# A change to a kernel

A Trainium2 kernel in raw Bass. Each change is traced through the code before it is run; then its result is given, and at the end why.

## The inputs

From the reference program:

~~~python
D_MODEL = 1024
BATCH = 1
SEQ = 1024
DEPTH = 1
RET_HEADS = 4
RET_HEAD_DIM = D_MODEL // 2 // RET_HEADS
RET_WIDTH = RET_HEADS * RET_HEAD_DIM
RET_CHUNK = 128
DN_HEADS = 4
DN_HEAD_DIM = D_MODEL // 2 // DN_HEADS
DN_WIDTH = DN_HEADS * DN_HEAD_DIM
DN_CHUNK = 64
CONV_WIDTH = 4
ROPE_THETA = 10000.0
N_GROUPS = 4
EXPERTS_PER_GROUP = 8
N_EXPERTS = N_GROUPS * EXPERTS_PER_GROUP
TOP_K = 2
D_EXPERT = D_MODEL // 2
N_MOD = 6
NORM_EPS = 1e-6
IN_COLS = 4 * RET_WIDTH + 4 * DN_WIDTH + 2 * DN_HEADS
GRID_W = 64
NA_HEAD_DIM = 64
NA_WIDTH = D_MODEL // 2
NA_HEADS = NA_WIDTH // NA_HEAD_DIM
NA_KH = 8
NA_KW = 16
GLA_HEADS = 4
GLA_VAL_WIDTH = D_MODEL - NA_WIDTH
GLA_DV = GLA_VAL_WIDTH // GLA_HEADS
GLA_DK = GLA_DV // 2
GLA_KEY_WIDTH = GLA_HEADS * GLA_DK
GLA_GATE_RANK = 16
GLA_GATE_NORM = 16.0
GLA_CHUNK = 64
D_MIX = NA_WIDTH + GLA_VAL_WIDTH
D_FF = 4 * D_MODEL
D_IN = sum(IN_SPLITS)
EPS = 1e-6
_drawn_inputs = setup_inputs
def setup_inputs(seed=0):
    out = dict(first_inputs(seed))
    for name, value in second_inputs(seed + 1).items():
        if name != "x":
            out[name + "_2"] = value
    return out
def setup_inputs(seed=0):
    import zlib
    import numpy as np
    out = dict(_drawn_inputs(seed))
    spreads = {}
    factors = {'dn_norm_w': 3.976,
     'norm2_w': 2.831,
     'b_group': 3.707,
     'b_expert': 5.624,
     'final_norm_w': 4.217,
     'ln_mix_g_2': 3.141,
     'na_rpb_2': 143.125,
     'gla_gate_bias_fwd_2': 4.309,
     'gla_gate_bias_bwd_2': 4.503,
     'gla_norm_g_2': 20.675,
     'ln_ff_g_2': 10.845,
     'ln_final_g_2': 21.625}
    for name, (base, spread) in spreads.items():
        noise = np.random.default_rng([zlib.crc32(name.encode()), seed]).standard_normal(out[name].shape)
        drawn = base * np.exp(spread * noise) if base else spread * noise
        out[name] = __import__('jax').numpy.asarray(drawn.astype(out[name].dtype))
    for name, factor in factors.items():
        out[name] = (out[name] * factor).astype(out[name].dtype)
    return out
~~~

## The kernel

This version passes the check below. Parts that the changes do not touch are left out, as marked.

~~~python
from contextlib import ExitStack, contextmanager
import numpy as np
import concourse.bass as bass
from concourse import mybir
F32 = mybir.dt.float32
I32 = mybir.dt.int32
U32 = mybir.dt.uint32
ALU = mybir.AluOpType
ACT = mybir.ActivationFunctionType
AX = mybir.AxisListType
ds = bass.ds
P = 128
T = 1024
D = 1024
NT = T // P
NK = D // P
BANK = 512
NEG = -1.0e30
EPS = 1e-6
RH = 4
DH = 128
RC = 128
DC = 64
GROUPS, PER_GROUP = 4, 8
NE = GROUPS * PER_GROUP
DE = D // 2
BLOCKS = 2 * T // P + NE
ROWS, W = 16, 64
KH, KW = 8, 16
NAH, NAD = 8, 64
DK, DV = 64, 128
DFF = 4 * D
NF = DFF // P
IN1 = 8 * 512 + 8
IN2 = 3 * 512 + 2 * 256 + 2 * 512 + 32
LEVELS = (1, 2, 4, 8, 16, 32)
def shape_constants():
# ... lines 38 to 47 left out
    c["chunk"] = same
    c["before"] = j < i[None, :]
    for b in LEVELS:
        c[f"level{b}"] = (i[None, :] // (2 * b) == j // (2 * b)) & (i[None, :] % (2 * b) >= b) & (j % (2 * b) < b)
# ... lines 52 to 58 left out
    c["token"] = j + P * np.arange(NT)[None, :]
    c["steps"] = np.repeat(P * np.arange(NT)[None, :], P, 0)
    c["inv_freq"] = np.repeat((np.float32(10000.0) ** (-np.arange(0, DH, 2, dtype=np.float32) / np.float32(DH)))[None, :], P, 0)
    q = i % W
# ... lines 63 to 67 left out
class Line:
    def __init__(self, k, name, step=1, credit=0, engine=None):
        self.k, self.step, self.count, self.engine = k, step, credit, engine
        self.sem = k.ctx.enter_context(k.nc.semaphore(name))
        self.name = name
        k.lines.append(self)
    def __call__(self, instruction):
        instruction.then_inc(self.sem, self.step)
        self.count += self.step
        loop = self.k.loop
        assert loop is None or self in loop.per, f"{self.name} is not among the loop's lines"
        return Mark(self, self.count, loop)
class Mark:
    def __init__(self, line, at, loop, ago=0):
        self.line, self.at, self.loop, self.ago = line, at, loop, ago
    def before(self, rounds):
        return Mark(self.line, self.at, self.loop, self.ago + rounds)
    def order(self):
        back = self.ago * self.loop.per[self.line] * self.line.step if self.loop else 0
        return (self.at - back) if self.loop is None or not self.loop.over else self.value()
    def value(self):
        if self.loop is None:
            return self.at
        per = self.loop.per[self.line] * self.line.step
        if self.loop.over:
            return self.at + (self.loop.n - 1) * per
        return self.loop.i * per + (self.at - self.ago * per)
class Rounds:
    def __init__(self, k, n, per):
        self.k, self.n, self.per, self.over = k, n, dict(per), False
    def __enter__(self):
        assert self.k.loop is None
        self.k.loop = self
        self.base = {line: line.count for line in self.per}
        self.fori = self.k.nc.Fori(0, self.n)
        self.i = self.fori.__enter__()
        return self
    def last(self, line, ago=1):
        return Mark(line, self.base[line] + self.per[line] * line.step, self, ago)
    def step(self, line, nth, ago=1):
        return Mark(line, self.base[line] + nth * line.step, self, ago)
    def __exit__(self, *failed):
        self.fori.__exit__(*failed)
        if failed[0] is None:
            made = {line: (line.count - self.base[line]) // line.step for line in self.per}
            assert made == self.per, "steps a round: " + ", ".join(f"{x.name} {n}" for x, n in made.items())
            for line, per in self.per.items():
                line.count = self.base[line] + self.n * per * line.step
            self.over = True
            self.k.loop = None
class Program:
    CREDIT = 256
    def __init__(self, nc, ctx, io, tap=None):
        self.nc, self.ctx, self.io, self.lines, self.loop, self.areas = nc, ctx, io, [], None, 0
        self.tap = tap
        self.v = Line(self, "vector_steps", credit=self.CREDIT, engine=nc.vector)
        self.a = Line(self, "scalar_steps", credit=self.CREDIT, engine=nc.scalar)
        self.p = Line(self, "tensor_steps", credit=self.CREDIT, engine=nc.tensor)
        self.g = Line(self, "gpsimd_steps", credit=self.CREDIT, engine=nc.gpsimd)
        for line in (self.v, self.a, self.p, self.g):
            line.engine.sem_inc(line.sem, self.CREDIT)
        self.slot = [Line(self, f"load_slot{n}", step=16) for n in range(10)]
        self.soft = [Line(self, f"soft_slot{n}", step=16) for n in range(5)]
        self.store = Line(self, "stores", step=16)
        self.passed = ctx.enter_context(nc.semaphore("waits_passed"))
    def area(self, shape, dtype=F32):
        self.areas += 1
        return self.nc.sbuf_tensor(f"area{self.areas}", list(shape), dtype)
    def wait(self, engine, *marks):
        latest = {}
        for m in marks:
            if m.line not in latest or m.order() > latest[m.line].order():
                latest[m.line] = m
        for m in latest.values():
            engine.wait_ge(m.line.sem, m.value())
    @contextmanager
    def only(self, engine, cond, line, steps):
        before = self.now(line)
        with engine.If(cond):
            yield
        assert line.count == before[0].at + steps * line.step
        with engine.Else():
            self.wait(engine, *before)
            engine.sem_inc(line.sem, steps * line.step)
    def settled(self, engine):
        engine.sem_inc(self.passed, 1)
    def now(self, *lines):
        return [Mark(x, x.count, self.loop) for x in lines]
    def meet(self):
        assert self.loop is None
        for engine in (self.nc.sync, self.nc.vector, self.nc.scalar, self.nc.tensor, self.nc.gpsimd):
            for line in self.lines:
                if line.count:
                    engine.wait_ge(line.sem, line.count)
    def rounds(self, n, **per):
        return Rounds(self, n, {self.named(k): c for k, c in per.items() if c})
    def named(self, k):
        lines = {"v": self.v, "a": self.a, "p": self.p, "g": self.g, "store": self.store}
        lines.update({f"s{n}": x for n, x in enumerate(self.slot)})
        lines.update({f"q{n}": x for n, x in enumerate(self.soft)})
        return lines[k]
    def take(self, line, after, chain):
        own = self.now(line) if chain else [m for m in after if m.line is line]
        self.wait(line.engine, *own, *[m for m in after if m.line is not line])
    def V(self, instruction, *args, after=(), chain=True, **kw):
        self.take(self.v, after, chain)
        return self.v(instruction(*args, **kw))
    def A(self, out, in_, func, after=(), chain=True, **kw):
        self.take(self.a, after, chain)
        return self.a(self.nc.scalar.activation(out, in_, func, **kw))
    def G(self, instruction, *args, after=(), **kw):
        self.take(self.g, after, True)
        return self.g(instruction(*args, **kw))
def wide(ap, axis, n):
    shape = list(ap.shape)
    shape.insert(axis, n)
    return ap.unsqueeze(axis).broadcast_to(shape)
def interleave(*streams):
    streams = list(streams)
    while streams:
        streams = [x for x in streams if next(x, x) is not x]
def spread(dram, n, parts=P):
    return bass.AP(dram.tensor, dram.offset, [[0, parts], [1, n]])
def rstd(k, out, total, n, m, eps=EPS):
    v = k.nc.vector
    m = k.V(v.tensor_scalar, out, total, 1.0 / n, eps, ALU.mult, ALU.add, after=[m])
    m = k.V(v.reciprocal, out, out, after=[m])
    return k.A(out, out, ACT.Sqrt, after=[m])
def norm_transpose(k, x, xT, scale, shift, xn_dram=None):
    nc = k.nc
    with ExitStack() as c:
        sq = c.enter_context(k.area([P, D], F32))
        xn = c.enter_context(k.area([P, D], F32))
        ss = c.enter_context(k.area([P, 2], F32))
        store = 1 if xn_dram is not None else 0
        with k.rounds(NT, a=2 + NK // 2, v=3 + NK // 2, p=2, q4=store) as r:
            i = r.i
            m = k.A(sq[:, :], x[:, ds(i, 1), :].squeeze(1), ACT.Square, accum_out=ss[:, 0:1], after=[r.step(k.v, 2)])
            m = rstd(k, ss[:, 1:2], ss[:, 0:1], D, m)
            before = [r.last(k.p)] + ([r.last(k.soft[4])] if store else [])
            m = k.V(nc.vector.tensor_scalar, xn[:, :], x[:, ds(i, 1), :].squeeze(1), ss[:, 1:2], None, ALU.mult,
                    after=[m] + before)
            if store:
                k.wait(nc.gpsimd, m)
                k.soft[4](nc.gpsimd.dma_start(xn_dram[ds(i * P, P), :], xn[:, :]))
            for half in range(2):
                bank = k.bank[half]
# ... lines 215 to 219 left out
                for q in range(4):
# ... lines 221 to 223 left out
                    if half == 0:
                        k.A(dst, src, ACT.Identity, scale=scale[:, f:f + 1],
                            bias=shift[:, f:f + 1] if shift is not None else 0.0, after=[t])
                    elif shift is not None:
                        k.V(nc.vector.tensor_scalar, dst, src, scale[:, f:f + 1], shift[:, f:f + 1],
                            ALU.mult, ALU.add, after=[t])
                    else:
                        k.V(nc.vector.tensor_scalar, dst, src, scale[:, f:f + 1], None, ALU.mult, after=[t])
    k.meet()
def load_columns(k, slot, wbuf, w, col, n, after=()):
    k.wait(k.nc.sync, *after)
    return k.slot[slot](k.nc.sync.dma_start(wbuf, w[:, ds(col, n)].rearrange("(k p) c -> p k c", p=P)))
def project(k, xT, w, col0, chunks, evacuate, v=0, a=0, g=0):
    nc = k.nc
    with ExitStack() as c:
        wbuf = [c.enter_context(k.area([P, NK, BANK], F32)) for _ in range(2)]
        def chunk(s, at, before, used):
            loaded = load_columns(k, s, wbuf[s][:, :, :], w, at * BANK + col0, BANK, after=used)
            for m in range(NT):
                k.wait(nc.tensor, *before(m))
                if m == 0:
                    k.wait(nc.tensor, loaded)
                for f in range(NK):
                    t = nc.tensor.matmul(k.bank[m][:, :], xT[:, f, m * P:(m + 1) * P], wbuf[s][:, f, :],
                                         start=f == 0, stop=f == NK - 1)
                evacuate(at, m, k.bank[m], k.p(t))
        if chunks % 2 == 0 and chunks > 2:
            with k.rounds(chunks // 2, p=2 * NT, v=2 * v, a=2 * a, g=2 * g, s0=1, s1=1) as r:
                chunk(0, r.i * 2, lambda m: [r.last(k.v), r.last(k.a)], [r.step(k.p, NT)])
                made = k.now(k.v, k.a)
                chunk(1, r.i * 2 + 1, lambda m: made, [r.last(k.p)])
        else:
            for n in range(chunks):
                made = k.now(k.v, k.a)
                chunk(n % 2, n, lambda m: made, k.now(k.p) if n > 1 else [])
    k.meet()
def modulation(k, mod, gates):
    nc, io = k.nc, k.io
    third = 2 * D
    with ExitStack() as c:
# ... lines 264 to 271 left out
        k.wait(nc.vector, bias, silu)
        with k.rounds(NK // 2, v=6, s0=1, s1=1, s2=1, s3=1, s4=1, s5=1) as r:
            for h in range(2):
                for j in range(3):
                    s = 3 * h + j
                    k.wait(nc.sync, r.step(k.v, s + 1))
                    m = k.slot[s](nc.sync.dma_start(wa[s][:, :], io["w_ada"][ds((r.i * 2 + h) * P, P), j * third:(j + 1) * third]))
                    part = acc[:, j * third:(j + 1) * third]
                    k.V(nc.vector.scalar_tensor_tensor, part, wa[s][:, :], cT[:, ds(r.i * 2 + h, 1)], part, ALU.mult, ALU.add,
                        after=[m, r.step(k.v, s - 2, ago=0) if h else r.step(k.v, s + 4)])
        done = k.now(k.v)
        k.wait(nc.tensor, *done)
        for j in range(6 * NK):
            t = nc.tensor.matmul(k.bank[0][:, j:j + 1], acc[:, j * P:(j + 1) * P], k.c("ones")[:, 0:1], start=True, stop=True)
        t = k.p(t)
        k.V(nc.vector.tensor_copy, mod[:, :], k.bank[0][:, 0:6 * NK], after=[t])
        for n, (gate, at) in enumerate(((gates[0], 2), (gates[1], 5))):
            for h in range(2):
                b = 1 + 2 * n + h
                t = k.p(nc.tensor.matmul(k.bank[b][:, :], k.c("ones"), acc[:, at * D + h * BANK:at * D + (h + 1) * BANK],
                                         start=True, stop=True))
                k.V(nc.vector.tensor_copy, gate[:, h * BANK:(h + 1) * BANK], k.bank[b][:, :], after=[t])
# ... lines 294 to 324 left out
def heads_norm(k, o, sq, ss, weight, gate, n, m, gate_mark):
    v = k.nc.vector
    h = o.shape[1]
    m = k.V(v.tensor_tensor, sq, o, o, ALU.mult, after=[m])
    m = k.V(v.tensor_reduce, ss, sq, AX.X, ALU.add, after=[m])
    m = rstd(k, ss, ss, n, m)
    m = k.V(v.tensor_tensor, o, o, wide(ss, 2, n), ALU.mult, after=[m])
    if weight is not None:
        m = k.V(v.tensor_tensor, o, o, wide(weight, 1, h), ALU.mult, after=[m])
    return k.V(v.tensor_tensor, o, o, gate, ALU.mult, after=[m, gate_mark])
def transposes(k, bank, src, n=4, after=()):
    nc = k.nc
    k.wait(nc.tensor, *after)
    for h in range(n):
        t = nc.tensor.transpose(bank[:, h * P:(h + 1) * P], src[:, h * P:(h + 1) * P], k.c("ident"))
    return k.p(t)
def retention(k, hT, mixT, cos, sin):
    nc, io = k.nc, k.io
    v = nc.vector
    with ExitStack() as c:
        sb = lambda *s: c.enter_context(k.area(list(s), F32))
        qkvg = sb(P, NT, 4 * BANK)
        def evacuate(chunk, m, bank, mark):
            dst = qkvg[:, m, ds(chunk * BANK, BANK)]
            if m % 2:
                k.V(v.tensor_copy, dst, bank[:, :], after=[mark])
            else:
                k.A(dst, bank[:, :], ACT.Copy, after=[mark])
        project(k, hT, io["w_in"], 0, 4, evacuate, v=4, a=4)
        qk, qkT, kw, t1, sT = sb(P, 2 * BANK), sb(P, 2 * BANK), sb(P, BANK), sb(P, 2 * BANK), sb(P, BANK)
# ... lines 355 to 358 left out
        gamma = [1.0 - 2.0 ** (-5.0 - h) for h in range(RH)]
        with k.rounds(NT, v=17, a=5, g=3, p=5) as r:
            i = r.i
            row = qkvg[:, ds(i, 1), :].squeeze(1)
# ... lines 363 to 421 left out
def delta(k, hT, mixT):
# ... lines 423 to 425 left out
    with ExitStack() as c:
# ... lines 427 to 430 left out
        def keep_z(chunk, m, bank, mark):
            k.A(z[:, m, :], bank[:, :], ACT.Silu, after=[mark])
# ... lines 433 to 444 left out
        with ExitStack() as c2:
# ... lines 446 to 450 left out
            for s in range(2):
                k.V(v.memset, raw[s][:, 0:3], 0.0, after=[m])
            k.wait(nc.scalar, *k.now(k.v))
            def use(r, j, s, banks, mark):
                m = k.A(raw[s][:, 3:3 + BANK], banks[0][:, :], ACT.Copy, after=[mark, r.last(k.v)])
# ... lines 456 to 501 left out
        qT, kT, kbT, qgT, eg, dec, B, at = (sb(P, BANK) for _ in range(8))
# ... lines 503 to 507 left out
        with k.rounds(NT, v=44, a=18, g=5, p=24) as r:
# ... lines 509 to 544 left out
            mB = k.V(v.tensor_tensor, B[:, :], k.bank[4][:, :], dec[:, :], ALU.mult, after=[t, md])
            mat = k.V(v.tensor_tensor, at[:, :], k.bank[5][:, :], dec[:, :], ALU.mult)
            mm = k.V(v.tensor_tensor, hd(BM[:, :]), hd(B[:, :]), wide(k.c("level1"), 1, RH), ALU.mult, after=[mB])
            mu = k.V(v.scalar_tensor_tensor, hd(U[:, :]), hd(BM[:, :]), -1.0, wide(k.c("ident"), 1, RH), ALU.mult, ALU.add, after=[mm])
            t = transposes(k, k.bank[6], BM[:, :], after=[mm])
            mx = k.V(v.scalar_tensor_tensor, hd(X[:, :]), hd(k.bank[6][:, :]), -1.0, wide(k.c("ident"), 1, RH), ALU.mult, ALU.add, after=[t])
            for b in LEVELS[1:]:
# ... lines 552 to 557 left out
                t = k.p(t)
                my = k.A(Y[:, :], k.bank[7][:, :], ACT.Copy, after=[t])
                k.wait(nc.tensor, my)
                for h in range(RH):
# ... lines 562 to 573 left out
            t = k.p(t)
            mw = k.A(nw[:, :], k.bank[7][:, :], ACT.Copy, scale=-1.0, after=[t])
            k.wait(nc.tensor, mw, mqg, mat)
            for q in range(2):
# ... lines 578 to 583 left out
                t = k.p(t)
                mv = k.A(vn[rows, :], k.bank[0][rows, :], ACT.Copy, after=[t])
                k.wait(nc.tensor, mv)
                for h in range(RH):
# ... lines 588 to 591 left out
                for h in range(RH):
                    s = slice(h * P, (h + 1) * P)
                    cs = slice(h * P + q * DC, h * P + (q + 1) * DC)
                    nc.tensor.matmul(k.bank[4][rows, s], qgT[:, cs], state[:, s], start=True, stop=False)
                    to = nc.tensor.matmul(k.bank[4][rows, s], at[rows, cs], vn[rows, s], start=False, stop=True)
                to = k.p(to)
                for h in range(RH):
                    s = slice(h * P, (h + 1) * P)
                    ms = k.V(v.scalar_tensor_tensor, state[:, s], state[:, s], gtot[:, q, ds(i, 1), h:h + 1].squeeze(1),
                             k.bank[1 + q][:, s], ALU.mult, ALU.add, after=[t, to] if h == 0 else [])
                k.wait(nc.tensor, ms)
            m = k.V(v.tensor_copy, o[:, :], k.bank[4][:, :], after=[to])
            m = heads_norm(k, hd(o[:, :]), hd(sq[:, :]), ss[:, :], dnw[:, :], hd(col(z, i)), DH, m, to)
            t = transposes(k, k.bank[5], o[:, :], after=[m])
            k.A(mixT[:, 4:6, ds(i * P, P)], k.bank[5][:, 0:2 * P].rearrange("p (h t) -> p h t", h=2), ACT.Copy, after=[t])
            k.A(mixT[:, 6:8, ds(i * P, P)], k.bank[5][:, 2 * P:].rearrange("p (h t) -> p h t", h=2), ACT.Copy)
    k.meet()
def residual(k, mixT, w, x, gate):
# ... lines 610 to 613 left out
        def add(chunk, m, bank, mark):
            dst = x[:, m, chunk * BANK:(chunk + 1) * BANK]
            if gate is None:
                k.V(nc.vector.tensor_tensor, dst, dst, bank[:, :], ALU.add, after=[mark])
                return
            t = tmp[m % 2]
            a = k.V(nc.vector.tensor_tensor, t[:, :], bank[:, :], gate[:, chunk * BANK:(chunk + 1) * BANK], ALU.mult,
                    after=[mark] + pending[m % 2])
            pending[m % 2] = [k.G(nc.gpsimd.tensor_tensor, dst, dst, t[:, :], ALU.add, after=[a])]
        project(k, mixT, w, 0, 2, add)
def route(k, h2T, gates, where, tokens, experts):
    nc, io = k.nc, k.io
    v = nc.vector
    NL = GROUPS + NE
    with ExitStack() as c:
        sb = lambda *s, dt=F32: c.enter_context(k.area(list(s), dt))
        wr, br = sb(P, NK, NL), sb(P, NL)
        lg, eq = sb(P, NT, NL), sb(P, NT, NE)
        gp, top, ix, ixf = sb(P, NT, 8), sb(P, NT, 8), sb(P, NT, 8, dt=U32), sb(P, NT, 8)
        sel = sb(P, NT, PER_GROUP)
        hot = sb(P, 2, NT, NE)
# ... lines 635 to 646 left out
        m = k.V(v.tensor_tensor, lg[:, :, :], k.bank[0][:, 0:NT * NL].rearrange("p (m e) -> p m e", m=NT),
                wide(br[:, :], 1, NT), ALU.add, after=[t, loaded])
        m1 = k.V(v.memset, gp[:, :, :], NEG)
        m = k.V(v.tensor_copy, gp[:, :, 0:GROUPS], lg[:, :, 0:GROUPS], after=[m, m1])
        for n in range(NT):
            mt = k.V(v.max, top[:, n, :], gp[:, n, :], after=[m])
            mi = k.V(v.max_index, ix[:, n, :], top[:, n, :], gp[:, n, :], after=[mt])
        m = k.V(v.tensor_copy, ixf[:, :, 0:1], ix[:, :, 0:1], after=[mi])
        m2 = k.V(v.tensor_tensor, gp[:, :, 0:GROUPS], gp[:, :, 0:GROUPS], top[:, :, 0:1].broadcast_to([P, NT, GROUPS]), ALU.subtract, after=[mi])
        m2 = k.A(gp[:, :, 0:GROUPS], gp[:, :, 0:GROUPS], ACT.Exp, after=[m2])
        mz = k.V(v.tensor_reduce, a1[:, :], gp[:, :, 0:GROUPS], AX.X, ALU.add, after=[m2])
        me = k.V(v.tensor_tensor, eq[:, :, 0:GROUPS], wide(k.c("row")[:, 0:GROUPS], 1, NT), ixf[:, :, 0:1].broadcast_to([P, NT, GROUPS]), ALU.is_equal, after=[m])
        for n in range(GROUPS):
            src = lg[:, :, GROUPS + n * PER_GROUP:GROUPS + (n + 1) * PER_GROUP]
            pick = eq[:, :, n:n + 1].broadcast_to([P, NT, PER_GROUP])
            if n == 0:
                ms = k.V(v.tensor_tensor, sel[:, :, :], src, pick, ALU.mult, after=[me])
            else:
                mp = k.V(v.tensor_tensor, both[:, :, 0:PER_GROUP], src, pick, ALU.mult, after=[ms])
                ms = k.V(v.tensor_tensor, sel[:, :, :], sel[:, :, :], both[:, :, 0:PER_GROUP], ALU.add, after=[mp])
# ... lines 667 to 681 left out
        for n in range(NT):
            for q in range(n + 1):
                t = nc.tensor.matmul(k.bank[1][:, n * NE:(n + 1) * NE], k.c("before" if q == n else "ones"), both[:, q, :],
                                     start=q == 0, stop=q == n)
        for q in range(NT):
# ... lines 687 to 690 left out
        first = sb(P, NE)
        m = k.V(v.tensor_tensor, cnt[:, :, :], k.bank[2][:, 0:NE].unsqueeze(2).broadcast_to([P, NE, NT]), wide(k.c("steps"), 1, NE), ALU.is_gt, after=[t])
        m = k.V(v.tensor_reduce, full[:, :], cnt[:, :, :], AX.X, ALU.add, after=[m])
        m = k.V(v.memset, upto[0][:, 0:16], 0.0)
# ... lines 695 to 700 left out
        m = k.V(v.tensor_tensor, first[:, :], total, full[:, :], ALU.subtract, after=[m])
        blk = sb(P, BLOCKS, NE)
        ef = sb(P, BLOCKS)
        m1 = k.V(v.tensor_tensor, blk[:, :, :], wide(total, 1, BLOCKS), k.c("row")[:, 0:BLOCKS].unsqueeze(2).broadcast_to([P, BLOCKS, NE]), ALU.is_le, after=[m])
        m1 = k.V(v.tensor_reduce, ef[:, :], blk[:, :, :], AX.X, ALU.add, after=[m1])
        m1 = k.V(v.tensor_scalar, ef[:, :], ef[:, :], float(NE - 1), None, ALU.min, after=[m1])
        k.V(v.tensor_copy, experts[:, 0:BLOCKS], ef[:, :], after=[m1])
        k.V(v.tensor_copy, experts[:, BLOCKS:], total[:, NE - 1:NE])
        rank, div, w2 = sb(P, NT), sb(P, NT), sb(P, NT, NE)
        row_of, blk_of = sb(P, NT, 2), sb(P, NT, 2)
        hp, hb = [sb(P, P) for _ in range(2)], [sb(P, BLOCKS) for _ in range(2)]
        pos = sb(P, NT, 2)
        ranks = k.bank[1][:, 0:NT * NE].rearrange("p (m e) -> p m e", m=NT)
        for j in range(2):
            m = k.V(v.tensor_tensor, w2[:, :, :], ranks, hot[:, j], ALU.mult, after=[m])
            mr = k.V(v.tensor_reduce, rank[:, :], w2[:, :, :], AX.X, ALU.add, after=[m])
            m = k.V(v.tensor_tensor, w2[:, :, :], wide(first[:, :], 1, NT), hot[:, j], ALU.mult, after=[mr])
            m = k.V(v.tensor_reduce, a1[:, :], w2[:, :, :], AX.X, ALU.add, after=[m])
            m = k.V(v.tensor_tensor, w2[:, :, 0:NT - 1], wide(rank[:, :], 2, NT - 1), wide(k.c("steps")[:, 1:NT], 1, NT), ALU.is_ge, after=[m])
            m = k.V(v.tensor_reduce, div[:, :], w2[:, :, 0:NT - 1], AX.X, ALU.add, after=[m])
            m = k.V(v.scalar_tensor_tensor, row_of[:, :, j:j + 1].squeeze(2), div[:, :], -float(P), rank[:, :], ALU.mult, ALU.add, after=[m])
            m = k.V(v.tensor_tensor, blk_of[:, :, j:j + 1].squeeze(2), div[:, :], a1[:, :], ALU.add, after=[m])
        m = k.V(v.scalar_tensor_tensor, pos[:, :, :], blk_of[:, :, :], float(P), row_of[:, :, :], ALU.mult, ALU.add, after=[m])
        k.V(v.tensor_copy, where[:, :, :], pos[:, :, :], after=[m])
        t = None
        for n in range(NT):
            for j in range(2):
                free = [t] if t is not None else []
                m1 = k.V(v.tensor_scalar, hp[j][:, :], k.c("row"), row_of[:, n, j:j + 1], None, ALU.is_equal, after=[m] + free)
                m2 = k.V(v.tensor_scalar, hb[j][:, :], k.c("row")[:, 0:BLOCKS], blk_of[:, n, j:j + 1], k.c("token")[:, n:n + 1],
                         ALU.is_equal, ALU.mult)
                k.wait(nc.tensor, m1, m2)
                t = k.p(nc.tensor.matmul(k.bank[3][:, 0:BLOCKS], hp[j][:, :], hb[j][:, :], start=n + j == 0, stop=n + j == NT))
        k.V(v.tensor_copy, tokens[:, 0:BLOCKS], k.bank[3][:, 0:BLOCKS], after=[t])
        k.V(v.memset, tokens[:, BLOCKS:], 0)
    k.meet()
def experts_pass(k, scale, shift, tokens, experts, xn, ys):
    nc, io = k.nc, k.io
    v, pe, sy, gp = nc.vector, nc.tensor, nc.sync, nc.gpsimd
    with ExitStack() as c:
        sb = lambda *s, dt=F32: c.enter_context(k.area(list(s), dt))
        w1 = [sb(P, NK, DE) for _ in range(2)]
        w3 = [sb(P, NK, DE) for _ in range(2)]
        w2 = [sb(P, DE // P, D) for _ in range(2)]
        rows = [sb(P, D) for _ in range(2)]
        idx = [sb(P, 1, dt=U32) for _ in range(2)]
        xsT = [sb(P, NK, P) for _ in range(2)]
        act, hid, hidT = (sb(P, DE) for _ in range(3))
        y = [sb(P, D) for _ in range(2)]
        PE_STEPS, ACT_STEPS, VEC_STEPS = 6, 7, 6
        def gather(at, s, after):
            m = k.G(gp.tensor_copy, idx[s][:, :], tokens[:, ds(at, 1)], after=after + k.now(k.soft[s]))
            k.wait(gp, m)
            k.settled(gp)
            return k.soft[s](gp.indirect_dma_start(out=rows[s][:, :], out_offset=None, in_=xn[:, :],
                                                   in_offset=bass.IndirectOffsetOnAxis(ap=idx[s][:, 0:1], axis=0)))
        def turn(s, half):
            return transposes(k, k.bank[half], rows[s][:, half * BANK:(half + 1) * BANK])
        def rows_out(s, half, t, before):
            for q in range(4):
                f = half * 4 + q
                src = k.bank[half][:, q * P:(q + 1) * P]
                if half:
                    m = k.V(v.tensor_scalar, xsT[s][:, f, :], src, scale[:, f:f + 1], shift[:, f:f + 1], ALU.mult, ALU.add,
                            after=[t] + before)
                else:
                    m = k.A(xsT[s][:, f, :], src, ACT.Identity, scale=scale[:, f:f + 1], bias=shift[:, f:f + 1], after=[t] + before)
            return m
        used_t = pe.value_load(experts[0:1, BLOCKS:BLOCKS + 1], min_val=0, max_val=BLOCKS)
        used_s = sy.value_load(experts[0:1, BLOCKS:BLOCKS + 1], min_val=0, max_val=BLOCKS)
        got = gather(0, 0, [])
        k.wait(pe, got)
        for half in range(2):
            rows_out(0, half, turn(0, half), [])
        k.wait(pe, *k.now(k.v, k.a))
        with k.rounds(BLOCKS // 2, s0=2, s1=2, s2=1, s3=1, q0=1, q1=1, q2=1, q3=1, g=2,
                      v=2 * VEC_STEPS, a=2 * ACT_STEPS, p=2 * PE_STEPS) as r:
            for s in range(2):
                at = r.i * 2 + s
                n = 1 - s
                there = used_s > at
                e = sy.value_load(experts[0:1, ds(at, 1)], min_val=0, max_val=NE - 1)
                for m in (r.step(k.p, PE_STEPS * s + 2), *k.now(k.slot[s], k.slot[2 + s])):
                    k.wait(sy, m)
                    k.settled(sy)
                k.slot[s](sy.dma_start(w1[s][:, :, :], io["w1"][ds(e, 1)].squeeze(0).rearrange("(k p) f -> p k f", p=P),
                                       cond=there, bounds_check="skip_entire_dma"))
                up = k.slot[s](sy.dma_start(w3[s][:, :, :], io["w3"][ds(e, 1)].squeeze(0).rearrange("(k p) f -> p k f", p=P),
                                            cond=there, bounds_check="skip_entire_dma"))
                k.wait(sy, r.step(k.p, PE_STEPS * s + 6))
                k.settled(sy)
                down = k.slot[2 + s](sy.dma_start(w2[s][:, :, :], io["w2"][ds(e, 1)].squeeze(0).rearrange("(k p) f -> p k f", p=P),
                                                  cond=there, bounds_check="skip_entire_dma"))
                got = gather(at + 1, n, [r.step(k.p, PE_STEPS * n + 5) if n else r.step(k.p, 5)])
                with k.only(pe, used_t > at, k.p, PE_STEPS):
                    if s:
                        k.wait(pe, up, rowed[0], rowed[1])
                    else:
                        k.wait(pe, up, r.step(k.a, ACT_STEPS + 5), r.step(k.v, VEC_STEPS + 5))
                    ts = []
                    for j, w in enumerate((w1[s], w3[s])):
                        for f in range(NK):
                            t = pe.matmul(k.bank[2 + j][:, :], xsT[s][:, f, :], w[:, f, :], start=f == 0, stop=f == NK - 1)
                        ts.append(k.p(t))
                    k.wait(pe, got)
                    t0 = turn(n, 0)
                    k.wait(pe, Mark(k.v, k.v.count + 1, r))
                    th = transposes(k, k.bank[4], hid[:, :])
                    t1 = turn(n, 1)
                    k.wait(pe, Mark(k.a, k.a.count + 6, r), down)
                    for h in range(2):
                        for f in range(DE // P):
                            t = pe.matmul(k.bank[5 + h][:, :], hidT[:, f * P:(f + 1) * P], w2[s][:, f, h * BANK:(h + 1) * BANK],
                                          start=f == 0, stop=f == DE // P - 1)
                    td = k.p(t)
                ma = k.A(act[:, :], k.bank[2][:, :], ACT.Silu, after=[ts[0], Mark(k.v, k.v.count - 5, r)])
                k.V(v.tensor_tensor, hid[:, :], act[:, :], k.bank[3][:, :], ALU.mult, after=[ma, ts[1]])
                rowed = [rows_out(n, 0, t0, [ts[1]]), rows_out(n, 1, t1, [ts[1]])]
                k.A(hidT[:, :], k.bank[4][:, :], ACT.Copy, after=[th])
                m1 = k.A(y[s][:, 0:BANK], k.bank[5][:, :], ACT.Copy, after=[td, r.last(k.soft[2 + s])])
                m2 = k.V(v.tensor_copy, y[s][:, BANK:], k.bank[6][:, :], after=[td, r.last(k.soft[2 + s])])
                k.wait(gp, m1, m2)
                k.soft[2 + s](gp.dma_start(ys[ds(at * P, P), :], y[s][:, :]))
    k.meet()
def combine(k, x, gates, where, ys, gate2, norm_w):
    nc = k.nc
    v = nc.vector
    with ExitStack() as c:
        sb = lambda *s, dt=F32: c.enter_context(k.area(list(s), dt))
        y = [[sb(P, D) for _ in range(2)] for _ in range(2)]
        idx = [[sb(P, 1, dt=U32) for _ in range(2)] for _ in range(2)]
        sq, ss = sb(P, D), sb(P, 2)
        with k.rounds(NT // 2, q0=2, q1=2, v=18, a=4) as r:
            for s in range(2):
                n = r.i * 2 + s
                xt = x[:, ds(n, 1), :].squeeze(1)
                for j in range(2):
                    mi = k.V(v.tensor_copy, idx[s][j][:, :], where[:, ds(n, 1), j:j + 1].squeeze(1), after=[r.last(k.soft[s])])
                    k.wait(nc.gpsimd, mi)
                    k.settled(nc.gpsimd)
                    got = k.soft[s](nc.gpsimd.indirect_dma_start(
                        out=y[s][j][:, :], out_offset=None, in_=ys[:, :],
                        in_offset=bass.IndirectOffsetOnAxis(ap=idx[s][j][:, 0:1], axis=0)))
                gt = gates[:, ds(n, 1), :].squeeze(1)
                m = k.V(v.tensor_scalar, y[s][0][:, :], y[s][0][:, :], gt[:, 0:1], None, ALU.mult, after=[got])
                m = k.V(v.scalar_tensor_tensor, y[s][0][:, :], y[s][1][:, :], gt[:, 1:2], y[s][0][:, :], ALU.mult, ALU.add, after=[m])
                m = k.V(v.tensor_tensor, y[s][0][:, :], y[s][0][:, :], gate2[:, :], ALU.mult, after=[m])
                mx = k.V(v.tensor_tensor, xt, xt, y[s][0][:, :], ALU.add, after=[m])
                m = k.A(sq[:, :], xt, ACT.Square, accum_out=ss[:, 0:1], after=[mx])
                m = rstd(k, ss[:, 1:2], ss[:, 0:1], D, m)
                k.V(v.scalar_tensor_tensor, xt, xt, ss[:, 1:2], norm_w[:, :], ALU.mult, ALU.mult, after=[m])
    k.meet()
def neighbourhood(k, nT, mixT, scratch):
    nc, io = k.nc, k.io
    v = nc.vector
    pairs = NAH // 2
    dr_w = (2 * KH - 1) * W
    with ExitStack() as c:
        sb = lambda *s: c.enter_context(k.area(list(s), F32))
        qkT = sb(P, 2 * pairs, T)
        val = sb(P, ROWS, BANK)
        def keep(r, j, s, banks, mark):
            m = k.A(qkT[:, ds(j, 1), 0:BANK].squeeze(1), banks[0][:, :], ACT.Copy, after=[mark])
            k.V(v.tensor_copy, qkT[:, ds(j, 1), BANK:].squeeze(1), banks[1][:, :], after=[mark])
        channels(k, nT, io["w_in_2"], 0, 2 * pairs, keep, p=2, v=2, a=2)
        k.meet()
        def keep_v(chunk, m, bank, mark):
            k.A(val[:, 2 * m, :], bank[:, :], ACT.Copy, after=[mark])
        project(k, nT, io["w_in_2"], 2 * BANK, 1, keep_v, a=NT)
        vv = val[:, :, :].rearrange("p (m t) c -> p m t c", t=2)
        for lo, hi, src in ((0, W, vv[W:P, 0:NT, 0, :]), (W, P, vv[0:W, 1:NT, 0, :])):
            n = NT if lo == 0 else NT - 1
            m = k.slot[0](nc.sync.dma_start(vv[lo:hi, 0:n, 1, :], src))
        bias = sb(P, pairs, dr_w)
        RW = 2 * W - 1
        k.slot[1](nc.sync.dma_start(scratch, wide(io["rpb"], 2, W)))
        k.wait(nc.sync, *k.now(k.slot[1]))
        for h in range(NAH):
            src = bass.AP(scratch.tensor, scratch.offset + h * (2 * KH - 1) * W * RW + W - 1, [[RW - 1, W], [W * RW, 2 * KH - 1], [1, W]])
            dst = bias[(h % 2) * W:(h % 2 + 1) * W, h // 2, :].rearrange("p (r c) -> p r c", c=W)
            m = k.slot[0](nc.sync.dma_start(dst, src))
        q2 = [sb(P, P) for _ in range(2)]
        sc = [sb(P, KH * W) for _ in range(2)]
        pT = [sb(P, KH * W) for _ in range(2)]
        ob = [sb(P, P) for _ in range(2)]
        st = [sb(P, 4) for _ in range(2)]
        for s in range(2):
            k.V(v.memset, q2[s][:, :], 0.0, after=[m])
        for p in range(pairs):
            b3 = bias[:, p, :].rearrange("p (r c) -> p r c", c=W)
            k.V(v.tensor_tensor, b3, b3, wide(k.c("window"), 1, 2 * KH - 1), ALU.add)
        k.meet()
        with k.rounds(ROWS, p=4 * pairs, v=5 * pairs, a=6 * pairs) as r:
            done = {}
            i = r.i
            lo = window_start(k, i)
            dr = k.nc.snap(lo - i + (KH - 1), min_val=0, max_val=KH - 1)
            for p in range(pairs):
                s = p % 2
                b = 4 * s
                before = done.get(s, [r.last(k.p)])
                k.A(q2[s][0:W, 0:W], qkT[0:W, p, ds(i * W, W)], ACT.Copy, scale=NAD ** -0.5, after=before)
                m = k.A(q2[s][W:P, W:P], qkT[W:P, p, ds(i * W, W)], ACT.Copy, scale=NAD ** -0.5)
                k.wait(nc.tensor, m, *(done.get(s) or [r.last(k.v), r.last(k.a)]))
                t = k.p(nc.tensor.matmul(k.bank[b][:, :], q2[s][:, :], qkT[:, pairs + p, ds(lo * W, KH * W)], start=True, stop=True))
                m = k.V(v.tensor_tensor, sc[s][:, :], k.bank[b][:, :], bias[:, p, ds(dr * W, KH * W)], ALU.add, after=[t])
                m = k.V(v.tensor_reduce, st[s][:, 0:1], sc[s][:, :], AX.X, ALU.max, after=[m])
# ... lines 908 to 916 left out
                t = k.p(t)
                m = k.A(ob[s][:, :], k.bank[b + 2][:, 0:P], ACT.Copy, scale=st[s][:, 3:4], after=[t, mr])
                k.wait(nc.tensor, m)
                t = k.p(nc.tensor.transpose(k.bank[b + 3][:, 0:P], ob[s][:, :], k.c("ident")))
                k.A(mixT[0:W, p, ds(i * W, W)], k.bank[b + 3][0:W, 0:W], ACT.Copy, after=[t])
                m = k.A(mixT[W:P, p, ds(i * W, W)], k.bank[b + 3][W:P, W:P], ACT.Copy)
                done[s] = [m, mr, t]
    k.meet()
def window_start(k, i):
    lo = (i - KH // 2) * (i >= KH // 2) - (i - (ROWS - KH // 2)) * (i >= ROWS - KH // 2)
    return k.nc.snap(lo, min_val=0, max_val=ROWS - KH)
def log_sigmoid(k, out, x, t, m):
    v = k.nc.vector
    m = k.A(t, x, ACT.Abs, after=[m])
    m = k.A(t, t, ACT.Exp, scale=-1.0, after=[m])
    m = k.A(t, t, ACT.Ln, bias=1.0, after=[m])
    m = k.V(v.scalar_tensor_tensor, out, x, 0.0, t, ALU.min, ALU.subtract, after=[m])
    return k.V(v.tensor_scalar, out, out, 1.0 / 16.0, None, ALU.mult, after=[m])
def gla(k, nT, mixT):
# ... lines 936 to 938 left out
    RANK = 16
    hd = lambda ap, d=DH: ap.rearrange("p (h d) -> p h d", d=d)
    with ExitStack() as c:
        sb = lambda *s: c.enter_context(k.area(list(s), F32))
        qkvr = sb(P, NT, 3 * BANK)
        def keep(chunk, m, bank, mark):
            if chunk == 2:
                k.A(qkvr[:, m, 2 * BANK:], bank[:, :], ACT.Silu, after=[mark])
            else:
                k.V(v.tensor_copy, qkvr[:, m, chunk * BANK:(chunk + 1) * BANK], bank[:, :], after=[mark])
        project(k, nT, io["w_in_2"], 3 * BANK, 3, keep)
# ... lines 950 to 983 left out
        for back in (False, True):
            sums, mask = ("after", "behind") if back else ("upto", "upto")
            zero = k.V(v.memset, state[:, :, :], 0.0, after=k.now(k.p))
            k.wait(nc.tensor, zero)
            with k.rounds(NT, p=9 if back else 8, v=25 if back else 18, a=8 if back else 5, g=1) as r:
                i = nc.snap((NT - 1) - r.i, min_val=0, max_val=NT - 1) if back else r.i
                row = qkvr[:, ds(i, 1), :].squeeze(1)
                ml = k.V(v.tensor_copy, lt[:, :], la[int(back)][:, ds(i, 1), :].squeeze(1), after=[r.last(k.p)])
                mv = k.A(vt[:, :], row[:, BANK:2 * BANK], ACT.Copy, after=[r.last(k.p)])
                k.wait(nc.tensor, ml, mv, r.last(k.v), r.last(k.a))
                nc.tensor.matmul(k.bank[0][:, 0:KW2], k.c(sums), lt[:, :], start=True, stop=True)
# ... lines 995 to 1062 left out
def mlp_up(k, nT, uT):
    nc = k.nc
    def use(r, j, s, banks, mark):
        for h in range(2):
            dst = uT[:, ds(j, 1), h * BANK:(h + 1) * BANK].squeeze(1)
            m = k.A(dst, banks[h][:, :], ACT.Relu, after=[mark])
            k.V(nc.vector.tensor_tensor, dst, dst, banks[h][:, :], ALU.mult, after=[m])
    channels(k, nT, k.io["w_ff1"], 0, NF, use, p=2, v=4, a=4)
    k.meet()
def mlp_down(k, uT, x_dram, out_dram):
    nc = k.nc
    v = nc.vector
    with ExitStack() as c:
# ... lines 1076 to 1079 left out
        with k.rounds(NK, s0=1, s1=1, s2=1, q4=1, p=4, a=1, v=3) as r:
            cols = ds(r.i * P, P)
            t = None
            k.wait(nc.sync, r.last(k.soft[4]))
            mx = k.slot[2](nc.sync.dma_start(xc[:, :, :], x_dram[:, cols].rearrange("(m p) c -> p m c", p=P)))
            for s in range(2):
                k.wait(nc.sync, r.step(k.p, s + 1))
                rows = k.io["w_ff2"][s * (DFF // 2):(s + 1) * (DFF // 2), cols]
                loaded = k.slot[s](nc.sync.dma_start(w[s][:, :, :], rows.rearrange("(f p) c -> p f c", p=P)))
                k.wait(nc.tensor, loaded, *([r.last(k.v), r.last(k.a)] if s == 0 else []))
                for f in range(NF // 2):
                    for h in range(2):
# ... lines 1092 to 1117 left out
def load_rows(k, x, dram):
    return k.slot[8](k.nc.sync.dma_start(x[:, :, :], dram.rearrange("(m p) c -> p m c", p=P)))
def build(nc, io, out, tap=None):
    with ExitStack() as ctx:
# ... lines 1122 to 1124 left out
        k.bank = [ctx.enter_context(nc.psum_tensor(f"bank{n}", [P, BANK], F32)) for n in range(8)]
# ... lines 1126 to 1129 left out
        at, where_const = 0, {}
# ... lines 1131 to 1134 left out
        xn_rows = nc.dram_tensor("xn_rows", [T, D], F32, kind="Internal").ap()
        y_rows = nc.dram_tensor("y_rows", [BLOCKS * P, D], F32, kind="Internal").ap()
        x_rows = [nc.dram_tensor(f"x_rows{n}", [T, D], F32, kind="Internal").ap() for n in range(4)]
        rpb_rows = nc.dram_tensor("rpb_rows", [NAH, 2 * KH - 1, W, 2 * W - 1], F32, kind="Internal").ap()
# ... lines 1139 to 1145 left out
        where, tokens = sb(P, NT, 2, dt=U32), sb(P, BLOCKS + 1, dt=U32)
        experts = sb(P, BLOCKS + 1, dt=I32)
        hT = sb(P, NK, T)
        def with_x(source, *steps):
            with k.area([P, NT, D], F32) as x:
                loaded = load_rows(k, x, source)
                k.wait(nc.vector, loaded)
                k.wait(nc.scalar, loaded)
                for step in steps:
                    step(x)
                k.meet()
        def to(dram):
            def step(x):
                k.wait(nc.sync, *k.now(k.v, k.g))
                k.store(nc.sync.dma_start(dram.rearrange("(m p) c -> p m c", p=P), x[:, :, :]))
            return step
# ... lines 1162 to 1222 left out
def kernel(**inputs):
    import concourse.bacc as bacc
    from concourse.bass_utils import run_bass_kernel_spmd as run
    arrays = arrays_of({n: np.asarray(v) for n, v in inputs.items()})
    nc = bacc.Bacc("TRN2", target_bir_lowering=False, num_devices=1)
    io = {n: nc.dram_tensor(f"in_{n}", a.shape, mybir.dt.from_np(a.dtype), kind="ExternalInput").ap() for n, a in arrays.items()}
    out = nc.dram_tensor("out", [1, T, D], F32, kind="ExternalOutput").ap()
    build(nc, io, out)
    result = run(nc, [{f"in_{n}": a for n, a in arrays.items()}], core_ids=[0])
    return result.results[0]["out"]
~~~

## The check

Each version is built for the chip and then run in the instruction-level simulator with its race detector on. The run must end, and the outputs must be finite and agree with the reference within bounds. A version can fail by a data race, a semaphore race, a deadlock, NaN or inf, wrong values, a read of memory that it has not written, or a refusal by the build. The simulator fills memory that was never written with NaN and refuses most reads of bytes that still belong to an earlier tile. The race detector takes semaphore waits and drains, with what follows from them, as order. Queue order serves between TensorE's matmuls and transposes, except in the row-tile case below; on another engine it does not order a compute instruction's write after an earlier compute instruction's read, whatever the distance. It also counts as data races, when nothing orders them, two engines on one PSUM bank and 32-partition quadrant, reads included; two matmuls from different row tiles of one tiling mode into one bank and quadrant; and two Pool instructions in which different Q7 cores both read or both write the same 16 partitions, the cores being counted from each operand's start partition. A wait on an engine's compute instruction covers its earlier compute instructions. Most reads of SBUF or PSUM bytes last written under another tensor's name are refused, padding included.

## Change 1, to the kernel above

~~~diff
--- before.py
+++ after.py
@@ -124,11 +124,11 @@
         self.a = Line(self, "scalar_steps", credit=self.CREDIT, engine=nc.scalar)
         self.p = Line(self, "tensor_steps", credit=self.CREDIT, engine=nc.tensor)
         self.g = Line(self, "gpsimd_steps", credit=self.CREDIT, engine=nc.gpsimd)
-        for line in (self.v, self.a, self.p, self.g):
+        self.slot = [Line(self, f"load_slot{n}", step=16, credit=self.CREDIT, engine=nc.sync) for n in range(10)]
+        self.store = Line(self, "stores", step=16, credit=self.CREDIT, engine=nc.sync)
+        for line in self.lines:
             line.engine.sem_inc(line.sem, self.CREDIT)
-        self.slot = [Line(self, f"load_slot{n}", step=16) for n in range(10)]
         self.soft = [Line(self, f"soft_slot{n}", step=16) for n in range(5)]
-        self.store = Line(self, "stores", step=16)
         self.passed = ctx.enter_context(nc.semaphore("waits_passed"))
     def area(self, shape, dtype=F32):
         self.areas += 1
@@ -141,13 +141,13 @@
         for m in latest.values():
             engine.wait_ge(m.line.sem, m.value())
     @contextmanager
-    def only(self, engine, cond, line, steps):
+    def only(self, engine, cond, line, steps, after=()):
         before = self.now(line)
         with engine.If(cond):
             yield
         assert line.count == before[0].at + steps * line.step
         with engine.Else():
-            self.wait(engine, *before)
+            self.wait(engine, *before, *after)
             engine.sem_inc(line.sem, steps * line.step)
     def settled(self, engine):
         engine.sem_inc(self.passed, 1)
@@ -749,7 +749,7 @@
         y = [sb(P, D) for _ in range(2)]
         PE_STEPS, ACT_STEPS, VEC_STEPS = 6, 7, 6
         def gather(at, s, after):
-            m = k.G(gp.tensor_copy, idx[s][:, :], tokens[:, ds(at, 1)], after=after + k.now(k.soft[s]))
+            m = k.G(gp.tensor_copy, idx[s][:, :], tokens[:, ds(at, 1)], after=after)
             k.wait(gp, m)
             k.settled(gp)
             return k.soft[s](gp.indirect_dma_start(out=rows[s][:, :], out_offset=None, in_=xn[:, :],
@@ -773,7 +773,7 @@
         for half in range(2):
             rows_out(0, half, turn(0, half), [])
         k.wait(pe, *k.now(k.v, k.a))
-        with k.rounds(BLOCKS // 2, s0=2, s1=2, s2=1, s3=1, q0=1, q1=1, q2=1, q3=1, g=2,
+        with k.rounds(BLOCKS // 2, s0=2, s1=2, s2=1, s3=1, s4=1, s5=1, q0=1, q1=1, g=2,
                       v=2 * VEC_STEPS, a=2 * ACT_STEPS, p=2 * PE_STEPS) as r:
             for s in range(2):
                 at = r.i * 2 + s
@@ -791,8 +791,8 @@
                 k.settled(sy)
                 down = k.slot[2 + s](sy.dma_start(w2[s][:, :, :], io["w2"][ds(e, 1)].squeeze(0).rearrange("(k p) f -> p k f", p=P),
                                                   cond=there, bounds_check="skip_entire_dma"))
-                got = gather(at + 1, n, [r.step(k.p, PE_STEPS * n + 5) if n else r.step(k.p, 5)])
-                with k.only(pe, used_t > at, k.p, PE_STEPS):
+                got = gather(at + 1, n, [r.step(k.p, PE_STEPS * s + 5)])
+                with k.only(pe, used_t > at, k.p, PE_STEPS, after=[got]):
                     if s:
                         k.wait(pe, up, rowed[0], rowed[1])
                     else:
@@ -817,10 +817,10 @@
                 k.V(v.tensor_tensor, hid[:, :], act[:, :], k.bank[3][:, :], ALU.mult, after=[ma, ts[1]])
                 rowed = [rows_out(n, 0, t0, [ts[1]]), rows_out(n, 1, t1, [ts[1]])]
                 k.A(hidT[:, :], k.bank[4][:, :], ACT.Copy, after=[th])
-                m1 = k.A(y[s][:, 0:BANK], k.bank[5][:, :], ACT.Copy, after=[td, r.last(k.soft[2 + s])])
-                m2 = k.V(v.tensor_copy, y[s][:, BANK:], k.bank[6][:, :], after=[td, r.last(k.soft[2 + s])])
-                k.wait(gp, m1, m2)
-                k.soft[2 + s](gp.dma_start(ys[ds(at * P, P), :], y[s][:, :]))
+                m1 = k.A(y[s][:, 0:BANK], k.bank[5][:, :], ACT.Copy, after=[td, r.last(k.slot[4 + s])])
+                m2 = k.V(v.tensor_copy, y[s][:, BANK:], k.bank[6][:, :], after=[td, r.last(k.slot[4 + s])])
+                k.wait(nc.scalar, m1, m2)
+                k.slot[4 + s](nc.scalar.dma_start(ys[ds(at * P, P), :], y[s][:, :]))
     k.meet()
 def combine(k, x, gates, where, ys, gate2, norm_w):
     nc = k.nc
~~~

### Trace

1. The hunks in order.
 - `Program.__init__`: the ten `slot` lines and `store` get `credit=256`, `engine=nc.sync`. The `sem_inc` loop now covers `self.lines` (v, a, p, g, the slots, store). `soft` stays without credit.
 - `only`: a new `after`, waited in the `Else` arm.
 - `gather`: `k.now(k.soft[s])` leaves the wait of the `idx[s]` copy.
 - `rounds`: `q2`, `q3` are replaced by `s4=1`, `s5=1`.
 - The loop's gather waits `r.step(k.p, PE_STEPS * s + 5)` in place of 11 for s=0 and 5 for s=1. `only` receives `after=[got]`.
 - The `y[s]` store moves from the gpsimd queue and `soft[2+s]` to the scalar queue and `slot[4+s]`. With it go gpsimd's waits on `m1, m2`.

2. Credits. Is every line with an engine incremented exactly once? At the loop, `self.lines` holds four compute lines, ten slots and the store, each with an engine, so each gets 256. `soft` is appended later and starts at 0. A first load on slot 0 makes the count 272, and its wait needs sync's 256 plus all 16 from the DMA. Sync performs the `sem_inc` before its own DMAs. `meet` uses `if line.count`, which now waits for 256 on unused slots, and that is met. The Trainium skill's DMA page does advise that a DMA's semaphore be 0 at its first use and that waits be multiples of 16. The 256 departs from the first half, while every threshold is still a multiple of 16. The printed code holds no check on this, so it remains a risk with no shown consequence.

3. Slots 4 and 5 in the loop. Modulation used them from sync; `meet` calls lie between. In round 0 `r.last(k.slot[4])` has value base, already reached. In round i it is base+16i, the previous round's store. Scalar waits for it before `m1` and vector before `m2`; then scalar waits `m1, m2` and issues the store. So `y[s]` is rewritten only after its previous store has landed. The next increment of slot 4 also follows scalar's wait for the previous one, so there is no overlapping count. Made per round: one for s=0 on slot 4 and one for s=1 on slot 5, matching `s4=1, s5=1`. A DMA from the scalar queue of SBUF to DRAM is legal. This closes.

4. The PE steps in one half: w1 group 1, w3 group 2, `t0` 3, `th` 4, `t1` 5, `td` 6. That gives 6 for s=0 and 7 to 12 for s=1. `t0` and `t1` of half s read `rows[n]`, n = 1-s. So `rows[1]` is read at steps 3 and 5, and `rows[0]` at 9 and 11. The gather in half s writes `rows[n]`, hence steady state needs the previous round's step 5 for s=0 and step 11 for s=1. The new expression gives exactly those. For a middle round i=10, s=1: value 120+base+11-12 = base+119, which is step 11 of round 9. Closed for rounds from 1 on.

5. The removed `soft` wait. Can the copy overwrite `idx[0]` while the previous gather still reads it? In steady state the wait on step 11 follows `k.wait(pe, got)`, so the earlier gather has completed. If the half was skipped, `Else` now waits `*before, *after` with `after=[got]` before adding its 6 steps. The gather's semaphore is likewise seen at its full count before the next gather increments it. In round 0, s=1, the previous gather on `soft[0]` is the one before the loop, and PE waited for it before `turn(0, 0)`. Any wait on that turn covers `idx[0]`. Closed.

6. Round 0, s=1 and `rows[0]`. Before the loop stand `got = gather(0, 0, [])`, `k.wait(pe, got)`, and then for half 0 and 1 `turn(0, half)`. Each `turn` ends in one `k.p`. Say p is B when the rounds begin: `turn(0, 0)` made B-1, `turn(0, 1)` made B. The gather in s=1 calls `gather(at + 1, 0, [r.step(k.p, 11)])`. `r.step` marks base+11 with ago=1 and `per` is 12, so at i=0 the value is B+11-12 = B-1. That wait is met once `turn(0, 0)` has completed. `turn(0, 1)`, which reads `rows[0][:, 512:1024]`, is the later instruction with value B.

7. Does something else order that read before the gather's write of `rows[0]`? The candidates on gpsimd are these:
 - Before s=1, gpsimd runs gather(1) into `rows[1]`, whose wait is B+5-12 = B-7, below what is already counted.
 - `take` with chain waits only for gpsimd's own `g` steps; those copies depend on tokens and on the same p waits.
 - `k.wait(gp, m)` waits for the copy into `idx[0]`, not for PE.
 - `k.wait(pe, *k.now(k.v, k.a))` before the loop holds PE, not gpsimd.
 - Sync's waits on p hold sync's DMAs, not gpsimd's.
 
 The `Fori` entry shows no barrier line; the code uses `meet` where it wants one, and none stands between the pre-loop turns and the loop.

8. How did the previous version order this read? Its s=1 wait was weaker still: B+5-12. But at the end of s=0 gpsimd executed `k.wait(gp, m1, m2)`. `m1` follows `td`, which follows `turn(0, 1)` on PE (and in a skipped half PE's `Else` waits its earlier count). So every earlier PE read was covered. That wait left gpsimd with the store, and the new step number falls one short in round 0.

9. Could timing hide it? Gpsimd issues gather(1) without a real p wait, then reaches the s=1 wait while gather(0), needed by `turn(0, 0)`, may still be moving. It is released by B-1, with four transposes of `turn(0, 1)` possibly still unfinished. The copy and descriptor work come in between, so values may well stay right. The check, however, takes waits and drains, with what follows from them, as order, not timing: a wait on B-1 covers `turn(0, 0)` and earlier, not the later turn. PE reading `rows[0]` and the DMA writing all of `rows[0]` are therefore unordered.

10. Remaining places. `bank[1]`, read by `rows_out(0, 1, ...)`, is guarded on PE by `k.wait(pe, *k.now(k.v, k.a))`. For s=0 in round 0, `rows[1]` has no earlier reader. No cycle appears: each half's gather waits for p of an earlier round, and PE waits for that gather afterwards, in both arms.

11. Weighing. The nonzero start of the DMA semaphores is a doubtful point with no consequence shown in the code. The short wait in round 0, s=1 is present on every run: the indirect DMA into `rows[0]` is not ordered after `turn(0, 1)`'s read of its second half. The forecast is a data race on `rows[0]` in SBUF.

Verdict before the run: it fails with a data race (chance of passing: 10 in 100).

### Result

The version failed with a data race.

~~~text
RaceCondition: Single-core race (core 0)
WRITE(area141) without proper synchronization with prior op READ(area141) which is PE instruction #2393, but this WRITE is only synchronized with PE instructions through #2392. The current op is SDMA packets on SWDGE queue 0 (qPoolDynamic) engines 0,1,2,3,4,5,6,7,8,9,10,11,12,13,14,15 (#10 on engine 0).
Prior Instruction I-4882 :  PE Matmult out=[dt.float32@bank1_set:[[512, 128], [1, 128]]] in=[dt.float32@area1_set:[[2722, 128], [1, 128]], dt.float32@area141_set+512:[[1024, 128], [1, 128]]] start_tensor_calc=True stop_tensor_calc=True is_transpose=True tile_size=(128, 128) tile_position=(0, 0) 
Current Instruction I-5256 :  PL DMACopy out=[dt.float32@area141_set:[[1024, 128], [1, 1024]]] in=[dt.float32@xn_rows_set:[[1024, 1024], [1, 1024]], dt.uint32@area143_set:[[1, 128], [1, 1]], R[Pool_last_index_5254]] queue=qPoolDynamic mode=Copy oob_is_err=True cce_op=AluOpType.bypass single_packet=False ant_dge_precooked=False  update:S[soft_slot0]+=16
~~~

## Trying a fix

Steps 6 to 8 found this fault: `area141` is `rows[0]`, PE #2393 is the last transpose of `turn(0, 1)` at B, and #2392 is the other turn's end at B-1. Gpsimd needs a wait on B before the rounds; later rounds already wait for step 11.

~~~diff
--- before.py
+++ after.py
@@ -774,4 +774,5 @@
             rows_out(0, half, turn(0, half), [])
         k.wait(pe, *k.now(k.v, k.a))
+        k.wait(gp, *k.now(k.p))
         with k.rounds(BLOCKS // 2, s0=2, s1=2, s2=1, s3=1, s4=1, s5=1, q0=1, q1=1, g=2,
                       v=2 * VEC_STEPS, a=2 * ACT_STEPS, p=2 * PE_STEPS) as r:
~~~

Gpsimd now passes B before any loop gather, so round 0's write of `rows[0]` follows both turns. The wait cannot deadlock: the turns need only gather(0), which is issued earlier. It adds no step to any line's count. What remains open is later code that the stopped run never reached, above all the credited load lines and the left-out loops; the printed waits there hold, so passing is likely. Chance of passing: 85 in 100.

The patched version passed the check.

The run confirms the wait, and the loop and later code now pass; the patched version was not run on a chip. It cures the fault and keeps the whole change. Round 0's gather into `rows[1]`, which did not need the wait, gives up overlap with the turns. One correction: "the last transpose" is false, since the read at +512 into the start of `bank1` is that turn's first.

## Why change 1 failed

The rule is the check's own: between a TensorE read and a DMA write, semaphore waits and drains, with what follows from them, count as order. Before the change, gpsimd's `k.wait(gp, m1, m2)` at the end of s=0 protected the read. The Trainium skill's architecture page calls unsynchronised access to the same memory a real hazard. The index copy and roughly 1 µs to SWDGE's first byte may leave a margin; chip harm is unclear.

The trace in hindsight. Step 6 decided it and holds: "B+11-12 = B-1", with `turn(0, 1)` at B; step 8 named the lost protection and holds too. Recounted, step 4's middle trip also holds: 120+base+11-12 = base+119, and 9*12+11 = 119.

Step 7's reading that the `Fori` entry gives no order agrees with the message. Step 2's doubt over the 256 credits is settled for the simulator, since the patched version keeps them; for the chip it stays open. Step 9's "values may well stay right" is a guess, not run. Step 3's use of slots 4 and 5 before the loop touches partly left-out code.

To carry over. When a store moves to another engine's queue, list what its waits also ordered for the old engine's later instructions. Then compute each `r.step` wait at round 0 against reads and writes issued before the loop, not only in steady state.
